# Reordering the projection schedule and the weight stream around the interleaved attention pipeline

A Trainium2 kernel in Tile, reviewed for correctness before it was run.

## The reference

~~~python
import math
import jax, jax.numpy as jnp
from jax import lax
import numpy as np
D_MODEL = 1024
BATCH = 1
SEQ = 512
DEPTH = 1
HEAD_DIM = 64
D_PLE = 256
A_WIDTH = D_MODEL // 2
A_HEADS = A_WIDTH // HEAD_DIM
MOBA_BLOCK = 256
MOBA_TOPK = 3
Q_BLOCK = 128
REL_BUCKETS = 32
REL_MAX_DIST = 128
B_WIDTH = D_MODEL // 4
POOL_WINDOWS = (2, 4, 8, 16)
B_GROUPS = len(POOL_WINDOWS)
B_GROUP = B_WIDTH // B_GROUPS
C_WIDTH = D_MODEL // 4
C_HEADS = C_WIDTH // HEAD_DIM
SGU_CHUNK = 128
D_MIX = A_WIDTH + B_WIDTH + C_WIDTH
IN_WIDTHS = (A_WIDTH,) * 4 + (B_WIDTH,) * 2 + (C_WIDTH,) * 3
D_IN = sum(IN_WIDTHS)
EPS = 1e-6
NEG = -1e30
kernel_name = "hybrid_moba_pool_sgu_trunk"
def rms_norm(x, g):
    x32 = x.astype(jnp.float32)
    y = x32 * lax.rsqrt(jnp.mean(x32 * x32, axis=-1, keepdims=True) + EPS)
    return (y * g.astype(jnp.float32)).astype(x.dtype)
def t5_bucket(n):
    max_exact = REL_BUCKETS // 2
    nf = jnp.maximum(n, 1).astype(jnp.float32)
    large = max_exact + (jnp.log(nf / max_exact) / math.log(REL_MAX_DIST / max_exact)
                         * (REL_BUCKETS - max_exact)).astype(jnp.int32)
    large = jnp.minimum(large, REL_BUCKETS - 1)
    return jnp.where(n < max_exact, n, large)
def moba_attention(q, k, v, rel_bias):
    B, S, H, D = q.shape
    nb = -(-S // MOBA_BLOCK)
    pad = nb * MOBA_BLOCK - S
    topk = min(MOBA_TOPK, nb)
    scale = D ** -0.5
    qh = jnp.transpose(q, (0, 2, 1, 3))
    kh = jnp.pad(jnp.transpose(k, (0, 2, 1, 3)), ((0, 0), (0, 0), (0, pad), (0, 0)))
    vh = jnp.pad(jnp.transpose(v, (0, 2, 1, 3)), ((0, 0), (0, 0), (0, pad), (0, 0)))
    k_blocks = kh.reshape(B, H, nb, MOBA_BLOCK, D)
    v_blocks = vh.reshape(B, H, nb, MOBA_BLOCK, D)
    k_mean = jnp.mean(k_blocks.astype(jnp.float32), axis=3)
    bias_tab = jnp.transpose(rel_bias).astype(jnp.float32)
    b_ix = jnp.arange(B)[:, None, None, None]
    h_ix = jnp.arange(H)[None, :, None, None]
    h_ix5 = jnp.arange(H)[None, :, None, None, None]
    blk_ids = jnp.arange(nb)
    in_blk = jnp.arange(MOBA_BLOCK)
    def q_block(qi):
        start = qi * Q_BLOCK
        qb = lax.dynamic_slice_in_dim(qh, start, Q_BLOCK, axis=2).astype(jnp.float32)
        t = start + jnp.arange(Q_BLOCK)
        own = start // MOBA_BLOCK
        gate = jnp.einsum('bhqd,bhnd->bhqn', qb, k_mean)
        gate = jnp.where(blk_ids < own, gate, NEG)
        top_val, top_idx = lax.top_k(gate, topk)
        sel_valid = top_val > NEG * 0.5
        k_sel = k_blocks[b_ix, h_ix, top_idx].astype(jnp.float32)
        v_sel = v_blocks[b_ix, h_ix, top_idx].astype(jnp.float32)
        sel_pos = top_idx[..., None] * MOBA_BLOCK + in_blk
        sel_bias = bias_tab[h_ix5, t5_bucket(t[:, None, None] - sel_pos)]
        sel_logits = jnp.einsum('bhqd,bhqnkd->bhqnk', qb, k_sel) * scale + sel_bias
        sel_logits = jnp.where(sel_valid[..., None], sel_logits, NEG)
        k_own = lax.dynamic_slice_in_dim(kh, own * MOBA_BLOCK, MOBA_BLOCK, axis=2).astype(jnp.float32)
        v_own = lax.dynamic_slice_in_dim(vh, own * MOBA_BLOCK, MOBA_BLOCK, axis=2).astype(jnp.float32)
        rel = t[:, None] - (own * MOBA_BLOCK + in_blk)[None, :]
        own_bias = bias_tab[:, t5_bucket(jnp.maximum(rel, 0))][None]
        own_logits = jnp.einsum('bhqd,bhkd->bhqk', qb, k_own) * scale + own_bias
        own_logits = jnp.where(rel >= 0, own_logits, NEG)
        logits = jnp.concatenate(
            [sel_logits.reshape(B, H, Q_BLOCK, topk * MOBA_BLOCK), own_logits], axis=-1)
        probs = jax.nn.softmax(logits, axis=-1)
        p_sel = probs[..., :topk * MOBA_BLOCK].reshape(B, H, Q_BLOCK, topk, MOBA_BLOCK)
        p_own = probs[..., topk * MOBA_BLOCK:]
        out = (jnp.einsum('bhqnk,bhqnkd->bhqd', p_sel, v_sel)
               + jnp.einsum('bhqk,bhkd->bhqd', p_own, v_own))
        return out.astype(q.dtype)
    outs = lax.map(q_block, jnp.arange(S // Q_BLOCK))
    return jnp.transpose(outs, (1, 0, 3, 2, 4)).reshape(B, S, H * D)
def multiscale_pool(xb, w_pool, pool_scale):
    B, S, C = xb.shape
    x32 = xb.astype(jnp.float32)
    cs = jnp.cumsum(x32, axis=1)
    count = jnp.arange(1, S + 1, dtype=jnp.float32)[None, :, None]
    groups = []
    for gi, w in enumerate(POOL_WINDOWS):
        c = cs[..., gi * B_GROUP:(gi + 1) * B_GROUP]
        lag = jnp.pad(c, ((0, 0), (w, 0), (0, 0)))[:, :S]
        mean = (c - lag) / jnp.minimum(count, float(w))
        groups.append(mean - x32[..., gi * B_GROUP:(gi + 1) * B_GROUP])
    pooled = jnp.stack(groups, axis=2)
    mixed = jnp.einsum('bsgc,gcd->bsgd', pooled, w_pool.astype(jnp.float32)).reshape(B, S, C)
    return (mixed * pool_scale.astype(jnp.float32)).astype(xb.dtype)
def spatial_gating(u, v, w_s, b_s):
    B, S, C = v.shape
    v32 = v.astype(jnp.float32)
    mu = jnp.mean(v32, axis=-1, keepdims=True)
    var = jnp.mean(jnp.square(v32 - mu), axis=-1, keepdims=True)
    vn = ((v32 - mu) * lax.rsqrt(var + EPS)).reshape(B, S // SGU_CHUNK, SGU_CHUNK, C_HEADS, C // C_HEADS)
    w_c = jnp.tril(w_s.astype(jnp.float32))
    mixed = (jnp.einsum('hts,bnshc->bnthc', w_c, vn)
             + jnp.transpose(b_s.astype(jnp.float32))[None, None, :, :, None])
    return (u.astype(jnp.float32) * mixed.reshape(B, S, C)).astype(u.dtype)
def setup_inputs(seed: int = 0) -> dict:
    key = jax.random.key(seed)
    ks = jax.random.split(key, 14)
    f32 = jnp.float32
    T = SGU_CHUNK
    return {
        'x': jax.random.normal(ks[0], (BATCH, SEQ, D_MODEL), f32),
        'p': jax.random.normal(ks[1], (DEPTH, BATCH, SEQ, D_PLE), f32),
        'norm_g': 1.0 + 0.1 * jax.random.normal(ks[2], (DEPTH, D_MODEL), f32),
        'w_in': jax.random.normal(ks[3], (DEPTH, D_MODEL, D_IN), f32) * D_MODEL ** -0.5,
        'w_out': jax.random.normal(ks[4], (DEPTH, D_MIX, D_MODEL), f32) * D_MIX ** -0.5,
        'rel_bias': 0.5 * jax.random.normal(ks[5], (REL_BUCKETS, A_HEADS), f32),
        'pool_w': jax.random.normal(ks[6], (DEPTH, B_GROUPS, B_GROUP, B_GROUP), f32) * B_GROUP ** -0.5,
        'pool_scale': 1.0 + 0.1 * jax.random.normal(ks[7], (DEPTH, B_WIDTH), f32),
        'sgu_w': jax.random.normal(ks[8], (DEPTH, C_HEADS, T, T), f32) * T ** -0.5,
        'sgu_b': 1.0 + 0.1 * jax.random.normal(ks[9], (DEPTH, C_HEADS, T), f32),
        'ple_w': jax.random.normal(ks[10], (DEPTH, D_PLE, D_MODEL), f32) * D_PLE ** -0.5,
        'ple_gate_w': jax.random.normal(ks[11], (DEPTH, D_MODEL, D_MODEL), f32) * D_MODEL ** -0.5,
        'final_g': 1.0 + 0.1 * jax.random.normal(ks[12], (D_MODEL,), f32),
    }
def reference(x, p, norm_g, w_in, w_out, rel_bias, pool_w, pool_scale, sgu_w, sgu_b,
              ple_w, ple_gate_w, final_g):
    B, S, _ = x.shape
    split_at = [int(s) for s in np.cumsum(IN_WIDTHS)[:-1]]
    h = x
    for i in range(DEPTH):
        hn = rms_norm(h, norm_g[i])
        z = hn @ w_in[i]
        qa, ka, va, ga, xb, gb, uc, vc, gc = jnp.split(z, split_at, axis=-1)
        ya = moba_attention(qa.reshape(B, S, A_HEADS, HEAD_DIM),
                            ka.reshape(B, S, A_HEADS, HEAD_DIM),
                            va.reshape(B, S, A_HEADS, HEAD_DIM), rel_bias) * jax.nn.silu(ga)
        yb = multiscale_pool(xb, pool_w[i], pool_scale[i]) * jax.nn.silu(gb)
        yc = spatial_gating(uc, vc, sgu_w[i], sgu_b[i]) * jax.nn.silu(gc)
        h = h + jnp.concatenate([ya, yb, yc], axis=-1) @ w_out[i]
        h = h + (p[i] @ ple_w[i]) * jax.nn.sigmoid(h @ ple_gate_w[i])
    return rms_norm(h, final_g)
_drawn_inputs = setup_inputs
def setup_inputs(seed=0):
    import zlib
    import numpy as np
    out = dict(_drawn_inputs(seed))
    spreads = {}
    factors = {}
    for name, (base, spread) in spreads.items():
        noise = np.random.default_rng([zlib.crc32(name.encode()), seed]).standard_normal(out[name].shape)
        drawn = base * np.exp(spread * noise) if base else spread * noise
        out[name] = __import__('jax').numpy.asarray(drawn.astype(out[name].dtype))
    for name, factor in factors.items():
        out[name] = (out[name] * factor).astype(out[name].dtype)
    return out
~~~

## The kernel before

This version deadlocked:

~~~text
DeadlockException: Deadlock detected!
Tile qs_7_1120 (needed by I-1134, InstActivation from kernel.py::309) is waiting for a slot of tag 'q' of pool 'gen' (bufs=4); all of that tag's slots are held by qs_3_673, qs_4_860, qs_5_861, qs_6_1119.
Tile raw_18_1306 (needed by I-1307, InstDMACopy from kernel.py::84) is waiting for a slot of tag 'raw' of pool 'wp' (bufs=3); all of that tag's slots are held by raw_15_1031, raw_16_1124, raw_17_1232.
If the tiles on a line above must be live at the same time, raise bufs= for their tag or give some of them another tag.
  line 724, in kernel: with tile.TileContext(nc) as tc:
~~~

~~~python
import math
from contextlib import ExitStack
import numpy as np
import concourse.bass as bass
import concourse.tile as tile
from concourse import mybir
from concourse.masks import make_identity
from concourse._compat import with_exitstack
F32 = mybir.dt.float32
F32R = mybir.dt.float32r
BF16 = mybir.dt.bfloat16
AF = mybir.ActivationFunctionType
ALU = mybir.AluOpType
P = 128
S = 512
D = 1024
NT = S // P
KD = D // P
HEADS = 8
HD = 64
DP = 256
EPS = 1e-6
BIG = 1e30
WINDOWS = (2, 4, 8, 16)
TW = 640
GATES = (4, 5, 6, 7, 0, 1, 2, 3)
UNIT = 4
WARM = 9
HELD = 6
RATE = 1.12
SS_AT = 2
POOL_WAIT = (4, 12)
def bucket_ranges():
    n = np.arange(0, S)
    nf = np.maximum(n, 1).astype(np.float32)
    large = 16 + (np.log(nf / np.float32(16)) / np.float32(math.log(8.0)) * np.float32(16)).astype(np.int32)
    b = np.where(n < 16, n, np.minimum(large, 31))
    out = []
    for v in range(32):
        at = np.nonzero(b == v)[0]
        out.append((int(at[0]), int(at[-1])))
    return out
@with_exitstack
def trunk(ctx: ExitStack, tc: tile.TileContext, t: dict, out: bass.AP):
    nc = tc.nc
    pool = lambda name, **k: ctx.enter_context(tc.tile_pool(name=name, **k))
    const = pool("const", bufs=1)
    wp = pool("wp", bufs=3)
    big = pool("big", bufs=1)
    gen = pool("gen", bufs=15)
    small = pool("small", bufs=4)
    dram = pool("dram", bufs=1, space=bass.MemoryType.DRAM)
    pm = pool("pm", bufs=3, space=bass.MemoryType.PSUM)
    pa = pool("pa", bufs=5, space=bass.MemoryType.PSUM)
    ctx.enter_context(tc.manual_schedule())
    def f(ap):
        return ap.bitcast(F32)
    def bank(p, name):
        return p.tile([P, 512], F32, tag="mm" if p is pm else "at", name=name)
    def temp(name, dt=F32):
        return gen.tile([P, 512], dt, tag="t", name=name)
    def cut_into(hi, lo, raw):
        nc.scalar.activation(hi, raw, AF.Copy)
        nc.vector.tensor_tensor(lo, raw, f(hi), op=ALU.subtract)
    def three(ps, lh, ll, rh, rl, first, last):
        return [lambda: nc.tensor.matmul(ps, lh, rh, start=first, stop=False),
                lambda: nc.tensor.matmul(ps, lh, rl, start=False, stop=False),
                lambda: nc.tensor.matmul(ps, ll, rh, start=False, stop=last)]
    def go(mms, n=UNIT):
        for i, m in enumerate(mms):
            m()
            if i % n == n - 1:
                yield
    def run(mms):
        for m in mms:
            m()
    stream = ([t["wv"][c] for c in range(4)] + [t[n][m] for m in range(3) for n in ("wq", "wk")]
              + [t["wxb"][0], t["wq"][3], t["wk"][3], t["wxb"][1], t["wvc"][0], t["wvc"][1], t["wu"][0], t["wu"][1]]
              + [t["wg"][c] for c in GATES] + [t["wo"][m] for m in range(KD)] + [t["wpg"][e, c] for e in range(2) for c in range(4)])
    raws, parts, used = [], [], [0]
    def fetch(upto):
        while len(raws) < min(upto, len(stream)):
            raw = wp.tile([P, 1024], F32, tag="raw", name=f"raw_{len(raws)}")
            nc.sync.dma_start(raw, stream[len(raws)])
            raws.append(raw)
    last_parts, lows = [], []
    def flush():
        for z in lows:
            z()
        lows.clear()
    def low(hi, lo, raw):
        return lambda: nc.vector.tensor_tensor(lo, raw, f(hi), op=ALU.subtract)
    def cut(upto):
        while len(parts) < min(upto, len(stream)):
            j = len(parts)
            fetch(j + 1)
            if j >= len(stream) - 2:
                if not last_parts:
                    last_parts.extend(big.tile([P, 2, 1024], F32R, tag=n, name=f"last_{n}") for n in ("ph", "pl"))
                hi, lo = (z[:, j - len(stream) + 2, :] for z in last_parts)
            else:
                hi, lo = (wp.tile([P, 1024], F32R, tag=n, name=f"{n}_{j}") for n in ("hi", "lo"))
            nc.scalar.activation(hi, raws[j], AF.Copy)
            lows.append(low(hi, lo, raws[j]))
            parts.append((hi, lo))
    def take(n=1):
        j = used[0]
        used[0] += n
        flush()
        cut(max(j + n, j + 3))
        if j == 0 or n > 1:
            flush()
        fetch(len(parts) + 3 - len(lows))
        return parts[j] if n == 1 else parts[j:j + n]
    zero = temp("zero")
    nc.vector.memset(zero, 0.0)
    pl_raw = [wp.tile([P, 1024], F32, tag="raw", name=f"raw_{n}") for n in ("pT", "plw0", "plw1")]
    for k in range(2):
        ks = slice(k * 512, (k + 1) * 512)
        nc.sync.dma_start(pl_raw[0][:, ks], t["pT"][:, ks])
        nc.sync.dma_start(pl_raw[1][:, ks], t["plw"][0][:, ks])
    nc.sync.dma_start(pl_raw[2], t["plw"][1])
    cols = const.tile([P, 10], F32, name="cols")
    nc.sync.dma_start(cols, t["cols"])
    relT = const.tile([HEADS, 32], F32, name="relT")
    nc.sync.dma_start(relT, t["relT"])
    xt = [big.tile([P, D], F32, tag="A", name=f"x_{j}", bufs=4) for j in range(4)]
    xk = [xt[k // 2][:, (k % 2) * 512:(k % 2 + 1) * 512] for k in range(KD)]
    for k in range(4):
        nc.sync.dma_start(xk[k], t["xT"][k])
    ident = const.tile([P, P], F32, name="ident")
    make_identity(nc, ident)
    flip = const.tile([P, P], F32, name="flip")
    nc.gpsimd.memset(flip, 0.0)
    nc.gpsimd.affine_select(flip, flip, pattern=[[1, P]], compare_op=ALU.not_equal, fill=1.0, base=-(P - 1), channel_multiplier=1)
    half = const.tile([P, 4], F32, name="half")
    nc.vector.memset(half, -0.5)
    ones = const.tile([P, 1], F32, name="ones")
    nc.vector.memset(ones, 1.0)
    warm = bank(pm, "ps_warm")
    zb = zero.bitcast(BF16)
    for _ in range(WARM):
        nc.tensor.matmul(warm, zb[:, :P], zb[:, :512], start=True, stop=True)
    tab = big.tile([HEADS, TW], F32, tag="ph", name="tab")
    nc.gpsimd.memset(tab, BIG)
    neg = const.tile([HEADS, 32], F32, name="neg")
    nc.gpsimd.tensor_scalar(neg, relT, -1.0, None, op0=ALU.mult)
    for b, (lo_d, hi_d) in enumerate(bucket_ranges()):
        n = hi_d - lo_d + 1
        a = 511 - hi_d
        nc.gpsimd.tensor_copy(tab[:, a:a + n], neg[:, b:b + 1].to_broadcast([HEADS, n]))
    tab_d = dram.tile([HEADS, TW], F32, name="tab_d")
    hth = big.tile([P, KD, S], F32R, tag="acth", name="hn_hi")
    htl = big.tile([P, KD, S], F32R, tag="actl", name="hn_lo")
    def gain(k):
        nc.scalar.activation(hth[:, k, :], xk[k], AF.Copy, scale=cols[:, k:k + 1])
        nc.vector.scalar_tensor_tensor(htl[:, k, :], xk[k], cols[:, k:k + 1], f(hth[:, k, :]), op0=ALU.mult, op1=ALU.subtract)
    pth, ptl = (wp.tile([P, 1024], F32R, tag=n, name=f"{n}_pT") for n in ("hi", "lo"))
    wh0, wl0 = (wp.tile([P, 1024], F32R, tag=n, name=f"{n}_plw0") for n in ("hi", "lo"))
    wh1, wl1 = (wp.tile([P, 1024], F32R, tag=n, name=f"{n}_plw1") for n in ("hi", "lo"))
    ple = [big.tile([P, D], F32, tag="ple", name=f"ple_{i}", bufs=4) for i in range(NT)]
    def ple_mm(ps, i, k, wh, wl):
        c = slice(k * 512 + i * P, k * 512 + (i + 1) * P)
        ks = slice(k * 512, (k + 1) * 512)
        run(three(ps, pth[:, c], ptl[:, c], wh[:, ks], wl[:, ks], k == 0, k == 1))
    ps0 = [bank(pa, f"ps_ple0{i}") for i in range(NT)]
    for k in range(2):
        ks = slice(k * 512, (k + 1) * 512)
        cut_into(pth[:, ks], ptl[:, ks], pl_raw[0][:, ks])
        cut_into(wh0[:, ks], wl0[:, ks], pl_raw[1][:, ks])
        for i in range(NT):
            ple_mm(ps0[i], i, k, wh0, wl0)
    fetch(1)
    for k in (4, 5):
        nc.sync.dma_start(xk[k], t["xT"][k])
    fetch(2)
    for k in (6, 7):
        nc.sync.dma_start(xk[k], t["xT"][k])
    cut_into(wh1, wl1, pl_raw[2])
    fetch(3)
    nc.sync.dma_start(tab_d, tab)
    gain(0)
    gain(1)
    for i in range(NT):
        nc.scalar.activation(ple[i][:, :512], ps0[i], AF.Copy)
        if i == 1:
            cut(1)
            flush()
    gain(2)
    gain(3)
    fetch(4)
    bias = []
    for h in range(HEADS):
        b_t = big.tile([P, 512], F32, tag="B", name=f"bias_{h}", bufs=8)
        nc.sync.dma_start(b_t, bass.AP(tensor=tab_d.tensor, offset=tab_d.offset + h * TW, ap=[[1, P], [1, 512]]))
        bias.append(b_t)
    for i in range(NT):
        ps = bank(pm, f"ps_ple1{i}")
        for k in range(2):
            ple_mm(ps, i, k, wh1, wl1)
        nc.scalar.activation(ple[i][:, 512:], ps, AF.Copy)
    for k in range(4, KD):
        gain(k)
    rstd = const.tile([P, NT], F32, name="rstd")
    rbc = temp("rbc")
    sqs = temp("sqs")
    sq_t = []
    def square(k):
        sq_t.append(temp(f"sq_{k}") if k else sqs)
        nc.scalar.activation(sq_t[k], xk[k], AF.Square)
        if k:
            nc.vector.tensor_tensor(sqs, sqs, sq_t[k], op=ALU.add)
    def row_scale():
        ps = bank(pm, "ps_ss")
        for i in range(NT):
            nc.tensor.matmul(ps[:, i:i + 1], sqs[:, i * P:(i + 1) * P], ones, start=True, stop=True)
        ms = const.tile([P, NT], F32, name="ms")
        nc.vector.tensor_scalar(ms, ps[:, :NT], 1.0 / D, EPS, op0=ALU.mult, op1=ALU.add)
        nc.gpsimd.tensor_tensor(rstd, ms, half, op=ALU.pow)
    def row_scale_wide():
        ps = bank(pm, "ps_rbc")
        for i in range(NT):
            nc.tensor.matmul(ps[:, i * P:(i + 1) * P], rstd[:, i:i + 1].to_broadcast([P, P]), ident, start=True, stop=True)
        nc.scalar.activation(rbc, ps, AF.Copy)
    def rescale(k):
        hn = temp(f"hn_{k}")
        nc.vector.scalar_tensor_tensor(hn, xk[k], cols[:, k:k + 1], rbc, op0=ALU.mult, op1=ALU.mult)
        nc.scalar.activation(hth[:, k, :], hn, AF.Copy)
        return low(hth[:, k, :], htl[:, k, :], hn)
    def value(i):
        v_t = big.tile([P, D], F32R, tag="A", name=f"v_{i}", bufs=4)
        v4 = v_t.rearrange("p (m b c) -> p m b c", b=4, c=HD)
        src = vps[i].rearrange("p (m e c) -> p m e c", e=2, c=HD)
        nc.scalar.activation(v4[:, :, 0::3, :], src, AF.Copy, scale=rstd[:, i:i + 1])
        for e in range(2):
            nc.vector.scalar_tensor_tensor(v4[:, :, 1 + e, :], src[:, :, e, :], rstd[:, i:i + 1], f(v4[:, :, 3 * e, :]),
                                           op0=ALU.mult, op1=ALU.subtract)
        vst.append(v_t)
    vst = []
    vps = [bank(pa, f"ps_v{i}") for i in range(NT)]
    for k in range(KD):
        if k % 2 == 0:
            wh, wl = take()
        if k < 2:
            for z in range(4 * k, 4 * k + 4):
                square(z)
        kk = k % 2
        for i in range(NT):
            run(three(vps[i], hth[:, k, i * P:(i + 1) * P], htl[:, k, i * P:(i + 1) * P],
                      wh[:, kk * 512:(kk + 1) * 512], wl[:, kk * 512:(kk + 1) * 512], k == 0, k == KD - 1))
        if k == SS_AT:
            row_scale()
        if k == SS_AT + 1:
            row_scale_wide()
        flush()
    for k in range(KD):
        lows.append(rescale(k))
        if k:
            lows.pop(0)()
    flush()
    sg_raw = temp("sg_raw")
    nc.sync.dma_start(sg_raw, t["sgT"])
    sgb = const.tile([P, 2, P], F32, name="sgb")
    for h in range(4):
        nc.sync.dma_start(sgb[(h % 2) * HD:(h % 2 + 1) * HD, h // 2, :],
                          bass.AP(tensor=t["sgb"].tensor, offset=t["sgb"].offset + h * P, ap=[[0, HD], [1, P]]))
    pw_raw = temp("pw_raw")[:, :256].rearrange("p (m q) -> p m q", m=2)
    nc.gpsimd.memset(pw_raw, 0.0)
    for g in range(4):
        r = slice((g % 2) * HD, (g % 2 + 1) * HD)
        nc.sync.dma_start(pw_raw[r, g // 2, r], t["pw"][g])
    inv = const.tile([P, 2], F32, name="inv")
    icnt = const.tile([P, 2, 16], F32, name="icnt")
    cnt = const.tile([P, 16], F32, name="cnt")
    nc.gpsimd.iota(cnt, pattern=[[1, 16]], base=1, channel_multiplier=0, allow_small_or_imprecise_dtypes=True)
    nc.gpsimd.affine_select(sg_raw.rearrange("p (h q) -> p h q", q=P), sg_raw.rearrange("p (h q) -> p h q", q=P),
                            pattern=[[0, 4], [1, P]], compare_op=ALU.is_ge, fill=0.0, base=0, channel_multiplier=-1)
    sgh = const.tile([P, 4 * P], F32R, name="sgh")
    sgl = const.tile([P, 4 * P], F32R, name="sgl")
    pwh = const.tile([P, 2, P], F32R, name="pwh")
    pwl = const.tile([P, 2, P], F32R, name="pwl")
    def prepare():
        cut_into(sgh, sgl, sg_raw)
        cut_into(pwh, pwl, pw_raw)
        for g, w in enumerate(WINDOWS):
            r = slice((g % 2) * HD, (g % 2 + 1) * HD)
            nc.vector.memset(inv[r, g // 2:g // 2 + 1], 1.0 / w)
            nc.vector.tensor_scalar(icnt[r, g // 2, :], cnt[r], float(w), None, op0=ALU.min)
        nc.vector.reciprocal(icnt, icnt)
    qk, probs, sums, score, heads, yat = {}, {}, {}, {}, {}, {}
    def project(name):
        wh, wl = take()
        ps = bank(pm, f"ps_{name}")
        mms = []
        for k in range(KD):
            w1, w2 = wh[:, k * P:(k + 1) * P], wl[:, k * P:(k + 1) * P]
            mms += three(ps, w1, w2, hth[:, k, :], htl[:, k, :], k == 0, k == KD - 1)
        return ps, mms
    side = []
    def make_q(m):
        ps, mms = project(f"q{m}")
        yield from go(mms)
        st = [gen.tile([P, 512], F32R, tag="q", name=f"qs_{2 * m + e}", bufs=4) for e in range(2)]
        b3 = lambda ap: ap.rearrange("p (i q) -> p i q", q=P)
        r = [slice(e * HD, (e + 1) * HD) for e in range(2)]
        def chain():
            sc = -1.0 / math.sqrt(HD)
            for e in range(2):
                nc.scalar.activation(b3(st[e][r[e]]), b3(ps[r[e]])[:, :, ::-1], AF.Copy, scale=sc)
            yield
            for e in range(2):
                nc.vector.scalar_tensor_tensor(b3(st[e][r[1 - e]]), b3(ps[r[e]])[:, :, ::-1], sc, f(b3(st[e][r[e]])),
                                               op0=ALU.mult, op1=ALU.subtract)
            qk[m] = [[z] for z in st]
        side.append(chain())
    def make_k(m):
        ps, mms = project(f"k{m}")
        yield from go(mms)
        r = [slice(e * HD, (e + 1) * HD) for e in range(2)]
        def chain():
            kl = gen.tile([P, 512], F32R, tag="kl", name=f"kl_{m}", bufs=2)
            kh = [gen.tile([P, 512], F32R, tag="kh", name=f"kh_{2 * m + e}", bufs=4) for e in range(2)]
            for e in range(2):
                nc.scalar.activation(kh[e][r[e]], ps[r[e]], AF.Copy)
            yield
            for e in range(2):
                nc.vector.tensor_tensor(kl[r[e]], ps[r[e]], f(kh[e][r[e]]), op=ALU.subtract)
                nc.scalar.activation(kh[e][r[1 - e]], ps[r[e]], AF.Copy)
            for e in range(2):
                qk[m][e] += [kh[e], kl]
        side.append(chain())
    lim = 0.5 * BIG * 256.0 / math.sqrt(HD)
    def scores(h, i):
        qs, kh, kl = qk[h // 2][h % 2]
        r = slice((h % 2) * HD, (h % 2 + 1) * HD)
        n = P * (i + 1)
        nn = max(n, 256)
        ps = bank(pa, f"ps_s{h}{i}")
        iq = slice(i * P, (i + 1) * P)
        nc.tensor.matmul(ps[:, :nn], qs[:, iq], kh[:, :nn], start=True, stop=False)
        nc.tensor.matmul(ps[:, :nn], qs[r, iq], kl[r, :nn], start=False, stop=True)
        sc = gen.tile([P, 512], F32, tag="p", name=f"s_{h}{i}", bufs=6)
        st = small.tile([P, 8], F32, tag="st", name=f"st_{h}{i}", bufs=8)
        probs[h, i], sums[h, i] = sc, st
        score[h, i] = ps
        if i >= 2:
            gs = gen.tile([P, 256], BF16, tag="gs", name=f"gs_{h}{i}", bufs=2)
            nc.scalar.activation(gs, ps[:, :256], AF.Copy, accum_out=st[:, 2:3])
    def lowest(h, i):
        n = P * (i + 1)
        sc, st, ps = probs[h, i], sums[h, i], score[h, i]
        b = bias[h][:, 512 - n:]
        if i < 2:
            nc.vector.tensor_tensor_reduce(sc[:, :n], ps[:, :n], b, 1.0, 3e38, ALU.add, ALU.min, st[:, 0:1])
        else:
            nc.vector.tensor_tensor_reduce(sc[:, :256], ps[:, :256], b[:, :256], 1.0, 3e38, ALU.add, ALU.min, st[:, 3:4])
            nc.vector.tensor_tensor_reduce(sc[:, 256:n], ps[:, 256:n], b[:, 256:], 1.0, 3e38, ALU.add, ALU.min, st[:, 4:5])
            nc.vector.tensor_scalar(st[:, 5:6], st[:, 2:3], lim, 1e38, op0=ALU.is_ge, op1=ALU.mult)
            nc.vector.scalar_tensor_tensor(st[:, 0:1], st[:, 3:4], st[:, 5:6], st[:, 4:5], op0=ALU.add, op1=ALU.min)
            nc.vector.tensor_tensor(st[:, 6:7], st[:, 0:1], st[:, 5:6], op=ALU.subtract)
    def powers(h, i):
        n = P * (i + 1)
        sc, st = probs[h, i], sums[h, i]
        if i < 2:
            nc.scalar.activation(sc[:, :n], sc[:, :n], AF.Exp, bias=st[:, 0:1], scale=-1.0, accum_out=st[:, 1:2])
        else:
            nc.scalar.activation(sc[:, :256], sc[:, :256], AF.Exp, bias=st[:, 6:7], scale=-1.0, accum_out=st[:, 1:2])
            nc.scalar.activation(sc[:, 256:n], sc[:, 256:n], AF.Exp, bias=st[:, 0:1], scale=-1.0, accum_out=st[:, 7:8])
    def normalise(h, i):
        n = P * (i + 1)
        sc, st = probs[h, i], sums[h, i]
        if i >= 2:
            nc.vector.tensor_tensor(st[:, 1:2], st[:, 1:2], st[:, 7:8], op=ALU.add)
        nc.vector.reciprocal(st[:, 2:3], st[:, 1:2])
        nc.vector.tensor_scalar(sc[:, :n], sc[:, :n], st[:, 2:3], None, op0=ALU.mult)
    def turn(h, i):
        if i == 0:
            heads[h] = [big.tile([P, NT, 512], F32R, tag=n, name=f"{n}_{h}") for n in ("ph", "pl")]
            for z in heads[h]:
                nc.gpsimd.memset(f(z[:, 3, 256:384]), 0.0)
        ph, pl = heads[h]
        n = i + 1
        ps = bank(pa, f"ps_t{h}{i}")
        for j in range(n):
            nc.tensor.transpose(ps[:, j * P:(j + 1) * P], probs[h, i][:, j * P:(j + 1) * P], flip)
        src = ps[:, :n * P].rearrange("p (j q) -> p j q", q=P)
        iq = slice(i * P, (i + 1) * P)
        nc.scalar.activation(ph[:, :n, iq], src, AF.Copy)
        return low(ph[:, :n, iq], pl[:, :n, iq], src)
    def weigh(h):
        ph, pl = heads[h]
        m, e = h // 2, h % 2
        if e == 0:
            yat[m] = temp(f"y_{m}")
        y = yat[m]
        ps = bank(pa, f"ps_o{h}")
        for j in range(NT):
            a = P * min(j, 2)
            lv = vst[j][:, h * P:(h + 1) * P]
            nc.tensor.matmul(ps[:, a:], lv, ph[:, j, a:], start=(j == 0), stop=False)
            nc.tensor.matmul(ps[:, a:], lv, pl[:, j, a:], start=False, stop=(j == NT - 1))
        r = slice(e * HD, (e + 1) * HD)
        o = slice((1 - e) * HD, (2 - e) * HD)
        nc.scalar.activation(y[r], ps[o], AF.Copy)
        return lambda: nc.vector.tensor_tensor(y[r], ps[r], y[r], op=ALU.add)
    def attention():
        tiles = [(h, i) for h in range(HEADS) for i in range(NT)]
        at = lambda d: tiles[d] if 0 <= d < len(tiles) else None
        add = None
        for s in range(len(tiles) + 4):
            part = turn(*at(s - 2)) if at(s - 2) else None
            if add:
                add()
                add = None
            yield
            if at(s - 3) and s % NT == 2:
                add = weigh(at(s - 3)[0])
            if at(s):
                scores(*at(s))
            if part:
                part()
            if at(s):
                lowest(*at(s))
            if at(s - 1):
                normalise(*at(s - 1))
            yield
            if at(s):
                powers(*at(s))
            yield
    vn = {}
    def make_vn():
        w = take(2)
        for i in range(NT):
            ps = bank(pm, f"ps_vc{i}")[:, :256]
            mms = []
            for k in range(KD):
                wh, wl = w[k // 4]
                c = slice((k % 4) * 256, (k % 4 + 1) * 256)
                mms += three(ps, hth[:, k, i * P:(i + 1) * P], htl[:, k, i * P:(i + 1) * P], wh[:, c], wl[:, c], k == 0, k == KD - 1)
            yield from go(mms, 2 * UNIT)
            def chain(i=i, ps=ps):
                bs = small.tile([P, 6], F32, tag="bs", name=f"bs_{i}")
                mv = small.tile([P, 4], F32, tag="mv", name=f"mv_{i}")
                nc.vector.bn_stats(bs, ps)
                nc.vector.bn_aggr(mv[:, :2], bs)
                nc.gpsimd.tensor_scalar(mv[:, 2:3], mv[:, 1:2], EPS, None, op0=ALU.add)
                nc.gpsimd.tensor_tensor(mv[:, 3:4], mv[:, 2:3], half[:, :1], op=ALU.pow)
                yield
                yield
                v = temp(f"vn_{i}")[:, :256]
                nc.vector.tensor_scalar(v, ps, mv[:, 0:1], mv[:, 3:4], op0=ALU.subtract, op1=ALU.mult)
                vs = temp(f"vns_{i}", F32R)
                nc.scalar.activation(vs[:, :256], v, AF.Copy)
                yield
                low(vs[:, :256], vs[:, 256:], v)()
                vn[i] = (vs[:, :256], vs[:, 256:])
            side.append(chain())
    def mix(m):
        y = temp(f"y_{6 + m}")
        for half_ in range(2):
            ps = bank(pm, f"ps_sg{m}{half_}")
            for a in range(2):
                vh, vl = vn[2 * half_ + a]
                c = slice(m * P, (m + 1) * P)
                w = slice(m * 256, (m + 1) * 256)
                run(three(ps[:, a * 256:(a + 1) * 256], vh[:, c], vl[:, c], sgh[:, w], sgl[:, w], True, True))
            p4 = ps.rearrange("p (a e q) -> p a e q", a=2, e=2)
            for e in range(2):
                r = slice(e * HD, (e + 1) * HD)
                nc.vector.tensor_tensor(
                    y[r, half_ * 256:(half_ + 1) * 256].rearrange("p (a q) -> p a q", a=2), p4[r, :, e, :],
                    sgb[r, m:m + 1, :].to_broadcast([HD, 2, P]), op=ALU.add)
        yat[6 + m] = y
    def make_u(m):
        ps, mms = project(f"u{m}")
        yield from go(mms)
        mix(m)
        nc.vector.tensor_tensor(yat[6 + m], ps, yat[6 + m], op=ALU.mult)
    def pooling(m):
        ps, mms = project(f"xb{m}")
        yield from go(mms)
        def chain():
            a = temp(f"pool_x{m}")
            nc.scalar.activation(a, ps, AF.Copy)
            two = [temp(f"pool_s{m}{z}") for z in range(2)]
            w_lo, w_hi = WINDOWS[2 * m], WINDOWS[2 * m + 1]
            step, src, dst = 1, a, 0
            while 2 * step <= w_hi:
                r = slice(0, P) if 2 * step <= w_lo else slice(HD, P)
                d = two[dst]
                nc.gpsimd.tensor_tensor(d[r, step:], src[r, step:], src[r, :512 - step], op=ALU.add)
                nc.gpsimd.tensor_copy(d[r, :step], src[r, :step])
                if 2 * step > w_lo:
                    nc.gpsimd.tensor_copy(d[:HD], src[:HD])
                src, dst, step = d, 1 - dst, 2 * step
            for _ in range(POOL_WAIT[m]):
                yield
            pf = two[dst]
            nc.vector.scalar_tensor_tensor(pf[:, 16:], src[:, 16:], inv[:, m:m + 1], a[:, 16:], op0=ALU.mult, op1=ALU.subtract)
            nc.vector.tensor_tensor(pf[:, :16], src[:, :16], icnt[:, m, :], op=ALU.mult)
            nc.vector.tensor_tensor(pf[:, :16], pf[:, :16], a[:, :16], op=ALU.subtract)
            yield
            ph, pl = temp(f"pooled_h{m}", F32R), temp(f"pooled_l{m}", F32R)
            nc.scalar.activation(ph, pf, AF.Copy)
            yield
            low(ph, pl, pf)()
            yield
            ps2 = bank(pm, f"ps_pool{m}")
            run(three(ps2, pwh[:, m, :], pwl[:, m, :], ph, pl, True, True))
            y = temp(f"y_{4 + m}")
            nc.scalar.activation(y, ps2, AF.Copy, scale=cols[:, 8 + m:9 + m])
            yat[4 + m] = y
        side.append(chain())
    yh, yl = {}, {}
    y4, held, busy, credit = [], [], [], [0]
    def gate(c):
        ps, mms = project(f"g{c}")
        yield from go(mms)
        def chain():
            sg = temp(f"sg_{c}")
            if len(yh) + len(held) < HELD:
                held.append(c)
                nc.scalar.activation(sg, ps, AF.Copy)
                while busy:
                    yield
                for _ in range(GATES.index(c)):
                    yield
                nc.scalar.activation(sg, sg, AF.Silu)
            else:
                nc.scalar.activation(sg, ps, AF.Silu)
            yield
            nc.vector.tensor_tensor(sg, sg, yat[c], op=ALU.mult)
            if c >= 4:
                hi, lo = (big.tile([P, 512], F32R, tag="B", name=f"y{n}_{c}", bufs=8) for n in "hl")
            else:
                if not y4:
                    y4.extend(big.tile([P, NT, 512], F32R, tag=n, name=f"y4{n}") for n in ("ph", "pl"))
                hi, lo = y4[0][:, c, :], y4[1][:, c, :]
            nc.scalar.activation(hi, sg, AF.Copy)
            yield
            low(hi, lo, sg)()
            yh[c], yl[c] = hi, lo
        side.append(chain())
    def tick():
        flush()
        for g in list(side):
            try:
                next(g)
            except StopIteration:
                side.remove(g)
        credit[0] += RATE
        while busy and credit[0] >= 1:
            credit[0] -= 1
            try:
                next(busy[0])
            except StopIteration:
                busy.clear()
    def through(g):
        for _ in g:
            tick()
    through(make_q(0))
    prepare()
    for i in range(NT):
        value(i)
    through(make_k(0))
    while side:
        tick()
    credit[0] = 0
    busy.append(attention())
    for m in (1, 2):
        through(make_q(m))
        through(make_k(m))
    through(pooling(0))
    through(make_q(3))
    through(make_k(3))
    through(pooling(1))
    through(make_vn())
    through(make_u(0))
    through(make_u(1))
    for c in GATES:
        through(gate(c))
    ht = []
    for j in range(4):
        h_t = big.tile([P, D], F32, tag="A", name=f"h_{j}", bufs=4)
        for z in range(2):
            nc.sync.dma_start(h_t[:, z * 512:(z + 1) * 512], t["xT"][2 * j + z])
            ht.append(h_t[:, z * 512:(z + 1) * 512])
    h2h = big.tile([P, KD, S], F32R, tag="acth", name="h_hi")
    h2l = big.tile([P, KD, S], F32R, tag="actl", name="h_lo")
    def part(m, ps, w, span):
        for c in span:
            cs = slice(c * P, (c + 1) * P)
            run(three(ps, w[0][:, cs], w[1][:, cs], yh[c], yl[c], c == GATES[0], c == GATES[-1]))
    def residual(m, ps):
        nc.vector.tensor_tensor(ht[m], ps, ht[m], op=ALU.add)
        cut_into(h2h[:, m, :], h2l[:, m, :], ht[m])
    w = take(2)
    ps = [bank(pm, f"ps_h{m}") for m in range(2)]
    for m in range(2):
        part(m, ps[m], w[m], GATES[:-1])
        while side:
            tick()
    for m in range(2):
        part(m, ps[m], w[m], GATES[-1:])
        residual(m, ps[m])
    for m in range(2, KD):
        w = take()
        ps = bank(pm, f"ps_h{m}")
        part(m, ps, w, GATES)
        flush()
        residual(m, ps)
    h2 = {(i, e): big.tile([P, 512], F32, tag="B", name=f"h2_{i}{e}", bufs=8) for e in range(2) for i in range(NT)}
    sq = const.tile([P, 4 * NT], F32, name="sq")
    def rows(i, e):
        tp = bank(pm, f"ps_hr{i}{e}")
        for k in range(4):
            nc.tensor.transpose(tp[:, k * P:(k + 1) * P], ht[4 * e + k][:, i * P:(i + 1) * P], ident)
        nc.scalar.activation(h2[i, e], tp, AF.Copy)
    def gated(i, c0, n, ps, dst, acc):
        g = temp(f"gate_{i}{c0}")[:, :n]
        nc.scalar.activation(g, ps, AF.Sigmoid)
        yield
        nc.vector.tensor_tensor(g, g, ple[i][:, c0:c0 + n], op=ALU.mult)
        nc.vector.tensor_tensor(dst, g, dst, op=ALU.add)
        yield
        junk = gen.tile([P, 512], BF16, tag="junk", name=f"fsq_{i}{c0}", bufs=2)
        nc.scalar.activation(junk[:, :n], dst, AF.Square, accum_out=acc)
    def norm(i, n):
        v1 = small.tile([P, 2], F32, tag="fv", name=f"fv_{i}")
        nc.vector.scalar_tensor_tensor(v1[:, 0:1], sq[:, 4 * i:4 * i + 1], D * EPS, sq[:, 4 * i + n:4 * i + n + 1], op0=ALU.add, op1=ALU.add)
        nc.gpsimd.tensor_tensor(v1[:, 1:2], v1[:, 0:1], half[:, :1], op=ALU.pow)
        return v1[:, 1:2]
    ps = [bank(pa, f"ps_g0{i}") for i in range(NT)]
    for c in range(4):
        wh, wl = take()
        for k in (2 * c, 2 * c + 1):
            z = slice((k % 2) * 512, (k % 2 + 1) * 512)
            for i in range(NT):
                run(three(ps[i], h2h[:, k, i * P:(i + 1) * P], h2l[:, k, i * P:(i + 1) * P], wh[:, z], wl[:, z], k == 0, k == KD - 1))
        flush()
        for n in (2 * c, 2 * c + 1):
            rows(n % NT, n // NT)
    fg = wp.tile([P, D], F32, tag="raw", name="fg")
    nc.sync.dma_start(fg, bass.AP(tensor=t["fg"].tensor, offset=t["fg"].offset, ap=[[0, P], [1, D]]))
    nc.gpsimd.tensor_scalar(fg, fg, math.sqrt(D), None, op0=ALU.mult)
    w = take(4)
    for i in range(NT):
        side.append(gated(i, 0, 512, ps[i], h2[i, 0], sq[:, 4 * i:4 * i + 1]))
    def second(i, a, b, n):
        ps = bank(pa, f"ps_g1{i}{n}")[:, :b - a]
        mms = []
        for k in range(KD):
            wh, wl = w[k // 2]
            z = slice((k % 2) * 512 + a, (k % 2) * 512 + b)
            mms += three(ps, h2h[:, k, i * P:(i + 1) * P], h2l[:, k, i * P:(i + 1) * P], wh[:, z], wl[:, z], k == 0, k == KD - 1)
        yield from go(mms)
        def chain():
            yield from gated(i, 512 + a, b - a, ps, h2[i, 1][:, a:b], sq[:, 4 * i + 1 + n:4 * i + 2 + n])
            if i == NT - 1:
                if n == 0:
                    nc.vector.tensor_tensor(h2[i, 1][:, a:b], h2[i, 1][:, a:b], fg[:, 512 + a:512 + b], op=ALU.mult)
                    nc.vector.tensor_tensor(sq[:, 4 * i:4 * i + 1], sq[:, 4 * i:4 * i + 1], sq[:, 4 * i + 1:4 * i + 2], op=ALU.add)
                return
            r = norm(i, 1)
            yield
            for e in range(2):
                es = slice(e * 512, (e + 1) * 512)
                nc.vector.scalar_tensor_tensor(h2[i, e], h2[i, e], r, fg[:, es], op0=ALU.mult, op1=ALU.mult)
                nc.sync.dma_start(out[i * P:(i + 1) * P, es], h2[i, e])
        side.append(chain())
    for i in range(NT - 1):
        through(second(i, 0, 512, 0))
    i = NT - 1
    nc.gpsimd.tensor_tensor(h2[i, 0], h2[i, 0], fg[:, :512], op=ALU.mult)
    through(second(i, 0, 256, 0))
    through(second(i, 256, 512, 1))
    while side:
        tick()
    r = norm(i, 2)
    rs = slice(i * P, (i + 1) * P)
    nc.scalar.activation(h2[i, 0], h2[i, 0], AF.Copy, scale=r)
    nc.vector.scalar_tensor_tensor(h2[i, 1][:, 256:], h2[i, 1][:, 256:], r, fg[:, 768:], op0=ALU.mult, op1=ALU.mult)
    nc.vector.tensor_scalar(h2[i, 1][:, :256], h2[i, 1][:, :256], r, None, op0=ALU.mult)
    nc.sync.dma_start(out[rs, 512:], h2[i, 1])
    nc.scalar.dma_start(out[rs, :512], h2[i, 0])
def _layout(i):
    a = {k: np.asarray(v) for k, v in i.items()}
    def rows(w, c0, c1, kk):
        k = w.shape[0] // P
        v = w[:, c0:c1].reshape(k // kk, kk, P, c1 - c0)
        return v.transpose(0, 2, 1, 3).reshape(k // kk, P, kk * (c1 - c0))
    w = a["w_in"][0]
    col = lambda c: rows(w, c, c + P, KD)[0]
    o = {
        "xT": a["x"][0].T.reshape(KD, P, S),
        "pT": a["p"][0, 0].T.reshape(2, P, S).transpose(1, 0, 2).reshape(P, 2 * S),
        "plw": np.stack([rows(a["ple_w"][0], e * 512, (e + 1) * 512, 2)[0] for e in range(2)]),
        "wq": np.stack([col(m * P) for m in range(4)]),
        "wk": np.stack([col(512 + m * P) for m in range(4)]),
        "wv": rows(w, 1024, 1536, 2),
        "wg": np.stack([col(c) for c in (1536, 1664, 1792, 1920, 2304, 2432, 3072, 3200)]),
        "wxb": np.stack([col(2048 + m * P) for m in range(2)]),
        "wu": np.stack([col(2560 + m * P) for m in range(2)]),
        "wvc": rows(w, 2816, 3072, 4),
        "wo": np.stack([rows(a["w_out"][0], m * P, (m + 1) * P, KD)[0] for m in range(KD)]),
        "wpg": np.stack([rows(a["ple_gate_w"][0], e * 512, (e + 1) * 512, 2) for e in range(2)]),
        "relT": a["rel_bias"].T,
        "cols": np.concatenate([a["norm_g"][0].reshape(KD, P).T, a["pool_scale"][0].reshape(2, P).T], axis=1),
        "sgT": a["sgu_w"][0].transpose(2, 0, 1).reshape(P, 4 * P),
        "sgb": a["sgu_b"][0],
        "pw": a["pool_w"][0],
        "fg": a["final_g"],
    }
    return {k: np.ascontiguousarray(v) for k, v in o.items()}
def kernel(**inputs):
    import concourse.bacc as _bacc
    from concourse.bass_utils import run_bass_kernel_spmd as _run
    nc = _bacc.Bacc("TRN2", target_bir_lowering=False, num_devices=1)
    arrays, args = {}, {}
    for name, a in _layout(inputs).items():
        arrays[f"in_{name}"] = a
        args[name] = nc.dram_tensor(f"in_{name}", a.shape, mybir.dt.from_np(a.dtype), kind="ExternalInput").ap()
    out = nc.dram_tensor("out_h", (S, D), F32, kind="ExternalOutput").ap()
    with tile.TileContext(nc) as tc:
        trunk(tc, args, out)
    r = _run(nc, [arrays], core_ids=[0])
    return np.asarray(r.results[0]["out_h"]).reshape(1, S, D)
~~~

## The change

The previous build stopped because the fourth query pair asked for slots of tag `q` while the attention pipeline had not yet consumed an earlier pair. The change delays the query and key projections for head pairs 2 and 3. It fills the gap with the first pooling branch before pair 2, then the second pooling branch and the spatial-gating values before pair 3. The weight stream is permuted the same way, so each `take()` still returns the weights its consumer expects. No buffer count, rate or arithmetic changes.

~~~diff
--- before.py
+++ after.py
@@ -73,10 +73,10 @@
                 yield
     def run(mms):
         for m in mms:
             m()
-    stream = ([t["wv"][c] for c in range(4)] + [t[n][m] for m in range(3) for n in ("wq", "wk")]
-              + [t["wxb"][0], t["wq"][3], t["wk"][3], t["wxb"][1], t["wvc"][0], t["wvc"][1], t["wu"][0], t["wu"][1]]
+    stream = ([t["wv"][c] for c in range(4)] + [t[n][m] for m in range(2) for n in ("wq", "wk")]
+              + [t["wxb"][0], t["wq"][2], t["wk"][2], t["wxb"][1], t["wvc"][0], t["wvc"][1], t["wq"][3], t["wk"][3], t["wu"][0], t["wu"][1]]
               + [t["wg"][c] for c in GATES] + [t["wo"][m] for m in range(KD)] + [t["wpg"][e, c] for e in range(2) for c in range(4)])
     raws, parts, used = [], [], [0]
     def fetch(upto):
         while len(raws) < min(upto, len(stream)):
@@ -566,16 +566,17 @@
     while side:
         tick()
     credit[0] = 0
     busy.append(attention())
-    for m in (1, 2):
-        through(make_q(m))
-        through(make_k(m))
+    through(make_q(1))
+    through(make_k(1))
     through(pooling(0))
+    through(make_q(2))
+    through(make_k(2))
+    through(pooling(1))
+    through(make_vn())
     through(make_q(3))
     through(make_k(3))
-    through(pooling(1))
-    through(make_vn())
     through(make_u(0))
     through(make_u(1))
     for c in GATES:
         through(gate(c))
~~~

## The check

The check is the build for the chip, then a run in the instruction-level simulator with its race detector on. The run must end, and the outputs must be finite and agree with the reference within bounds. The ways it can end:

A. it passes
B. a data race: two accesses to the same memory (SBUF, PSUM or DRAM) that nothing orders, a PSUM bank conflict among them
C. a semaphore race: a wait that different increments can meet, or an increment or clear that is not ordered with a wait and can change what the wait sees
D. deadlock or hang: instructions wait on each other for ever, whether the build finds the cycle, the simulator stops, or the run times out
E. NaN or inf turns up in an output or on the way
F. wrong values: finite, but they differ from the reference by more than the check allows
G. a read of memory that was never written or still holds another tile's data, or an access out of bounds
H. the build refuses the kernel: no space, an operand or instruction that the hardware rules do not allow, or a check of the builder such as low-precision accumulation
I. the chip stops the program with an error

## The review, before the run

**Weight stream against consumers.** `take()` is positional, so a mismatch would silently multiply by the wrong weights.
- The new stream is wv 0-3, q0 4, k0 5, q1 6, k1 7, xb0 8, q2 9, k2 10, xb1 11, wvc 12-13, q3 14, k3 15, u0 16, u1 17, then gates from 18.
- The calls run q0, k0, q1, k1, pooling(0), q2, k2, pooling(1), `make_vn` (`take(2)`), q3, k3, u0, u1, gates. They match one for one. The total stays 42 and every entry is [128,1024].

**Tick arithmetic.** A projection is 24 matmuls in units of 4, so 6 ticks; `make_vn` is 4×3 = 12. Counting from `busy.append(attention())`, projections end at: q1 6, k1 12, xb0 18, q2 24, k2 30, xb1 36, vn 48, q3 54, k3 60, u0 66, u1 72. Attention advances 1.12 steps per tick, and `scores` of tile s is step 3s+2.

**Tag `q` (4 slots), the old failure.**
- qs_5 is first written in tick 25, after 26 steps; qs_1 is last read by scores(1,3) at step 23.
- qs_7 is first written in tick 55, after 60 steps; qs_3 is last read at step 47. Before the change, qs_7 came after only 40 steps.
- `kh` and `kl` follow at ticks 31-32 and 61-62, also after their predecessors' last reads.

**Operands not ready in time (the opposite risk).**
- scores(4,0) is step 50, tick 45; qk[2] is complete at tick 32.
- scores(6,0) is step 74, tick 67; qk[3] is complete at tick 62. This is the smallest margin, five ticks, and it holds.

**`raw`, `hi`, `lo` (3 slots each).** `take(2)` at j=12 cuts part 14, flushes, and fetches raws 16 and 17. hi 12, 13 and 14 are live: three. `take` at j=14 cuts 15 and 16 into the slots of 12 and 13, whose matmuls have all been issued. At j=15, raws 17, 18 and 19 are live. This fits.

**Tag `t` (15 slots).** The peak is near tick 51: y_0, y_1, y_4, three pooling temporaries, two pooled halves, four `vns` and one `vn`, at most 13. In the gates there are eight y plus four held `sg`, so 12. Attention ends at tick 98 (109 steps), before the gates write tag `B` at tick 100.

**PSUM `pm` (3).** The tight point is tick 26: ps_pool0 is allocated while ps_q2 and ps_k2 are live, exactly three. At tick 52 ps_pool1 joins ps_q3, and ps_vc3 was read at tick 51. `mix` uses ps_u plus two. **`pa` (5)** peaks at three in attention.

**Least trusted: `heads[h]`, tags `ph`/`pl` with one slot.** `turn(h,0)` first writes the new tiles one step before `weigh(h-1)` reads the old ones. ACT and GpSimd block there, and PE must reach `weigh` without them.
- The pairs are steps 43/44 (ticks 39/40), 55/56 (50, or 50/51), 67/68 (60/61), 79/80 (71/72) and 91/92 (82/83).
- At 39/40, PE issues vc1 matmuls on weights cut earlier and a bank already free.
- At 60/61, `take` for u0 queues an ACT cut behind the block, and DVE then waits on that cut. u0's own weights were cut at j=14 and `weigh(4)` needs only data issued earlier, so PE proceeds.
- The others interleave ordinary matmul units. No cycle forms.

**Other data order.** `prepare()` runs before any pooling or mixing. `vn[3]` exists at tick 52, and `mix(0)` comes after tick 66. `yat[4..7]` exist before the gates multiply.

**GpSimd order.** The variance `pow` at tick 40 sits behind a blocked memset that `weigh(2)` releases. PE does not wait for that `pow`.

**Space and numerics.** Pools are unchanged, about 206 KiB per partition, under the roughly 208 KiB usable that the Trainium skill's SBUF page gives. Arithmetic is identical. Accumulation groups still open with `start=first`, and the two groups in a `mix` bank run one after the other. The code past the gates keeps its tick positions; it was not reached by the failed build, so some doubt stays there.

A 86%, B 1%, C 1%, D 6%, E 1%, F 2%, G 1%, H 2%, I 0%.

Forecast: A

## The result

The version passed the check.

## Why

**What the earlier run shows.** In the failed build the second `q` write of pair 3 stood too early in code.
- Its projections ended at ticks q1 6, k1 12, q2 18, k2 24, xb0 30, q3 36. The chain of `make_q(3)` therefore started in tick 37, after floor(36 × 1.12) = 40 attention steps.
- qs_7 (m=3, e=1) had to take the slot of qs_3, which `scores(3,3)` reads last. That is tile 15, step 3·15+2 = 47.
- So the waiter, the ScalarE write of qs_7, came first in code. The holder's last read came seven steps later.
- An early write alone is not a cycle. In the same build qs_5 was written after step 20, although qs_1 is last read at step 23, and the tool lists qs_5_861 as holding a slot.
- The qs_7 cycle closes because TensorE must pass the transposes of step 46 before it reaches step 47. Those need the `Exp` of step 42, which stands behind the qs_7 write in the ScalarE queue.
- The `raw_18` line follows from this. The cut that reads raw_15 is also queued behind that ScalarE write.

**Why the new order holds.**
- `make_q(3)` now ends at tick 54, so qs_7 is written after 60 steps. The read at step 47 already stands before it.
- Pair 2 also gained room: qs_5 is written after 26 steps, and its predecessor's last read is at step 23.

**The opposite edge.** Delaying a pair can starve attention.
- `scores(6,0)` is step 74, tick 67. `qk[m][e] += [kh[e], kl]` for pair 3 runs in tick 62.
- Placing pair 3 six ticks later, after `make_u(0)`, would complete it in tick 68. The line `qs, kh, kl = qk[h // 2][h % 2]` would then fail in Python (not run).

**Weights by position.** `take()` returns `parts[j]` with no name check.
- The new stream and the new calls agree entry by entry from wv 0-3 to u1 at 17.
- If the calls had moved and the stream had not, `pooling(0)` would have received `wq[2]`, which has the same shape. The result would be finite wrong values (not run).

**Weight slots.** The double take for `make_vn` now precedes pair 3.
- At j=14 parts 15 and 16 are cut into the slots of 12 and 13, whose matmuls are already issued. Live parts are 14, 15 and 16, exactly three.
- At j=15 the live raws are 17, 18 and 19, exactly three.

**PSUM and temporaries.**
- In `pm`, tick 26 holds ps_q2, ps_k2 and ps_pool0, exactly three banks.
- Tag `t` peaks near 13 of 15.

**The single-slot `ph`/`pl` handover.** `turn(h,0)` writes one step before `weigh(h-1)` reads the old tiles. ScalarE and GpSimd wait, and TensorE must reach `weigh` without them. At ticks 60/61 it does: the u0 weights were cut at j=14, a `pm` bank is free, and `weigh(4)` needs only earlier results.

**Not settled.** The two builds differ in several moves at once. Whether delaying pair 3 alone would have been enough is not run. The pass gives no slot occupancies, so the counts above rest on reading the code.

## On a chip

The pass does not show how the ScalarE and VectorE reads of one projection bank in `make_k` behave on silicon: the Trainium skill's PSUM page says two engines in the same bank and quadrant at once raise an error and that colliding reads mostly get wrong data. The simulator's race detector, which counts bank conflicts, reported none, and a chip run depends on the same emitted waits. Rounding on the chip and the speed of this order are also open, as no chip run is shown.

## The review in hindsight

The forecast was right. The deciding step was to turn the schedule into tick and step numbers and compare each `q` write with its predecessor's last read: "Before the change, qs_7 came after only 40 steps" against step 47, and 60 after the change. It also checked the opposite risk, data not ready for `scores(6,0)`, and named the five-tick margin.

There is one real gap. Under the place it trusted least it wrote "The pairs are steps 43/44 …", but the handover from `heads[h-1]` to `heads[h]` also happens at steps 19/20 and 31/32. These fall at ticks 17/18 and 28/29, inside the reordered window, where xb0 and k2 now run instead of q2 and xb0. They were not examined; nothing went wrong there.

It also treated "write after last read" as the test without closing the old cycle. qs_5 broke that order in the earlier build and still got a slot, so failing the test does not by itself mean a deadlock.

## What to carry to other kernels

When generators are interleaved at a fixed rate and a pool deadlocks, convert each slot's first write and its predecessor's last read into step numbers and compare them in code order. Moving work later to free a slot needs the matching check that its consumer does not arrive first. Where weights are fetched by position, compare the stream and the calls entry by entry, since equal shapes hide a mismatch. Under `tc.manual_schedule()`, as here, for a write that stands before the last read, check whether that read is itself queued behind the write or waits, through any chain of engines, on work queued behind it; either closes a cycle if no other slot of the tag can come free.
